# Hybrid windowed-pool and gated-convolution stream step with seven-product block matmuls

A Trainium2 kernel in raw Bass, and a series of changes to it. Each change is traced through the code, then its result is given.

The kernel normalises and transposes the input rows, then runs six phases of matrix products (`H0`, `H1`, `YA`, `YB`, `M0`, `M1`). Each output pair is built from seven block products on the tensor engine. The scalar engine rounds weights and operands to a high part, the vector engine subtracts to get the low part and forms the block sums, and both drain PSUM into `pb` tiles that rotate in rings. The sync queue loads weights, partial sums and next-phase operands, while Pool stores finished tiles, gates and block sums to DRAM scratch. Part of SBUF is an overlaid arena addressed by offset. Every hand-over between engines, including the reuse of arena bytes, is ordered by explicit semaphore counts.

## The inputs

The reference program's inputs, by name, type and shape:

~~~text
x_prompt: float32 [1, 1024, 2048]
x_sample: float32 [1, 64, 2048]
state_pool: float32 [1, 1, 15, 1024]
state_conv: float32 [1, 1, 2, 1024]
norm_g: float32 [1, 2048]
w_in: float32 [1, 2048, 10240]
b_gate: float32 [1, 4096]
w_pool_mix: float32 [1, 4, 256, 256]
pool_scale: float32 [1, 1024]
w_conv: float32 [1, 3, 1024]
w_proj_pool: float32 [1, 1024, 2048]
w_proj_conv: float32 [1, 1024, 2048]
w_out: float32 [1, 2048, 2048]
final_norm_g: float32 [2048]
~~~

## The kernel

This version passes the check below. Parts that the changes do not touch are left out, as marked.

~~~python
from contextlib import ExitStack
import concourse.bass as bass
from concourse import mybir
F32 = mybir.dt.float32
F32R = mybir.dt.float32r
ALU = mybir.AluOpType
ACT = mybir.ActivationFunctionType
P = 128
EPS = 1e-6
WINDOWS = (2, 4, 8, 16)
def bass_hybrid_stream_step(nc, x_prompt, x_sample, state_pool, state_conv, norm_g, w_in, b_gate,
                            w_pool_mix, pool_scale, w_conv, w_proj_pool, w_proj_conv, w_out,
                            final_norm_g, y_prompt, y_sample, new_pool_prompt, new_conv_prompt,
                            new_pool_sample, new_conv_sample):
    _, SEQ, D = x_prompt.shape
    DEC = x_sample.shape[1]
    E = w_proj_pool.shape[1]
    POOL_BUF = state_pool.shape[2]
    CONV_BUF = state_conv.shape[2]
    TAPS = w_conv.shape[1]
    GROUP = w_pool_mix.shape[2]
    HALO = POOL_BUF + CONV_BUF
    TOK = SEQ + DEC
    TH = TOK // 2
    HC = TH // 2
    A = 6 * P
    AH = A // 2
    B = TOK - A
    TT = -(-TOK // P)
    AT = A // P
    BT = -(-B // P)
    KD = D // P
    KE = E // P
    KQ = 4
    NG = E // GROUP
    R = 4
    assert KD == 4 * KQ and KE == 2 * KQ and NG == len(WINDOWS) and GROUP == 2 * P
    assert TH % 4 == 0 and TOK % P == DEC == BT * P - B
    NQ = 7
    TARGET = ((0, 0), (1, 1), (0, 1), (0, 1), (1, 1), (0, 0), (1, 0))
    XA, ZA, V, BG, CG, ZB, GA = (k * NG for k in range(7))
    GB = GA + 2 * NG
    ORDER, KIND = [], []
# ... lines 44 to 51 left out
    NIN = len(ORDER)
    NOUT = D // (2 * P)
    H0, H1, YA, YB, M0, M1 = range(6)
    SIZES = (NIN, NIN, NOUT, NOUT, NOUT, NOUT)
    FIRST = [sum(SIZES[:ph]) for ph in range(7)]
    NP = FIRST[6]
    NS = NQ * NP
    CONV0 = 4 * NG
    GB0 = 8 * NG
    NB = D // P
    def phase(g):
        return max(ph for ph in range(6) if FIRST[ph] <= g)
    def is_partial(g):
        return phase(g) in (H1, M1)
    ACT_Q = (0, 1, 2, 6)
# ... lines 67 to 76 left out
    def ring(g):
        ph = phase(g)
        if ph in (H0, H1):
            return (g - (ph == H1)) % 3
        return (g - FIRST[ph] + (ph in (YA, YB, M1))) % 2
    def position(g):
        ph = phase(g)
        return (g - FIRST[ph] + (ph in (H0, M0))) % SIZES[ph]
    def is_kept(g):
        return g + 1 in (FIRST[H1], FIRST[M1])
# ... lines 87 to 95 left out
    with ExitStack() as ctx:
        def sem(name):
            return ctx.enter_context(nc.semaphore(name))
        def tile(name, shape, dt=F32):
            return ctx.enter_context(nc.sbuf_tensor(name, [P, *shape], dt))
        OPS_B = NQ * KQ * 2 * TH * 4
        PB_B = 2 * TOK * 4
        XE_N = POOL_BUF + SEQ + POOL_BUF + DEC
        U_N = CONV_BUF + SEQ + CONV_BUF + DEC
        XE_B = -(-2 * XE_N * 4 // 32) * 32
        DS_B = 2 * 2 * HC * 4
# ... lines 107 to 111 left out
        ARENA = DS0 + PB_B
# ... lines 113 to 115 left out
        def at(name, offset, shape, dt=F32):
            n = 4
            for k in shape:
                n *= k
            assert offset + n <= ARENA, name
            return nc.alloc_sbuf_tensor_at(name, [P, *shape], dt, offset=base + offset)
# ... lines 122 to 151 left out
        OPM_B = NQ * KQ * 2 * AH * 4
# ... lines 153 to 170 left out
        NVEC = 2 * KD + KE + TAPS * KE
# ... lines 172 to 182 left out
        part = nc.dram_tensor("part", (NIN, P, 2 * TOK), F32, kind="Internal").ap()
        part_m = nc.dram_tensor("part_m", (NOUT, P, 2 * A), F32, kind="Internal").ap()
        gates = nc.dram_tensor("gates", (4 * NG, P, 2, TOK), F32, kind="Internal").ap()
        part_a = nc.dram_tensor("part_a", (NOUT, P, 2, TOK), F32, kind="Internal").ap()
        opq = {ph: nc.dram_tensor(f"opq{ph}", (P, 8, KQ, TH if ph < M0 else AH), F32, kind="Internal").ap()
               for ph in (H1, YA, YB, M0, M1)}
        raw_b = nc.dram_tensor("raw_b", (P, KD, B), F32, kind="Internal").ap()
        spill = nc.dram_tensor("spill", (A, D), F32, kind="Internal").ap()
        ps = [ctx.enter_context(nc.psum_tensor(f"ps{b}", [P, 2, 512], F32)) for b in range(4)]
        flat = [b[:, :, :].rearrange("p b n -> p (b n)") for b in ps]
        def bank(s):
            g, q = divmod(s, NQ)
            chain, other, third = g % 2, 1 - g % 2, 2
            k = third if q in (1, 3) else other if q == 5 else chain
            if phase(g) < M0:
                return k, (0, 1), HC
            return (1, (0,), AH) if q in (1, 3) else (0, (k,), AH)
        def psum(s):
            b, banks, n = bank(s)
            return ps[b][:, banks[0]:banks[-1] + 1, 0:n]
        def out_tile(g):
            return pb_first if g == 0 else pbm[ring(g)] if g >= FIRST[M0] else pb[ring(g)]
        def target(s):
            g, q = divmod(s, NQ)
            c, th = TARGET[q]
            _, banks, n = bank(s)
            w = n * len(banks)
            return out_tile(g)[:, c, th * w:(th + 1) * w].rearrange("p (b n) -> p b n", n=n)
        def operand(ph):
            return (ops, ops_raw) if ph < M0 else (opm, opm_raw)
        V_B, V_S, V_W = 0, 2 * KD, 2 * KD + KE
        def quarter(k):
            n = min(HC, SEQ - k * HC)
            yield 0, k * HC + POOL_BUF, n
            if n < HC:
                yield n, SEQ + 2 * POOL_BUF, HC - n
        def per_channel(c):
            return vec[:, c:c + 1]
        def f32(a):
            return a.bitcast(F32)
# ... lines 223 to 305 left out
        def weights_of(g, h):
            ph, j = phase(g), position(g)
            w, k0, c = {H0: lambda: (w_in, 0, ORDER[j]), H1: lambda: (w_in, E, ORDER[j]),
                        YA: lambda: (w_proj_pool, 0, j), YB: lambda: (w_proj_conv, 0, j),
                        M0: lambda: (w_out, 0, j), M1: lambda: (w_out, E, j)}[ph]()
            return w[0, k0:k0 + E, c * 2 * P:(c + 1) * 2 * P].rearrange("(kt h p) c -> h p kt c", h=2, p=P)[h]
        def raw_pair(m):
            return raw[:, m % 3, :].rearrange("p (kt c) -> p kt c", c=2 * P)
        def raw_block(g, c, h):
            return raw_pair(2 * g + h)[:, :, c * P:(c + 1) * P]
        def sb_of(g, q):
            return sb[:, (4 * g + q - 1) % 3, :].rearrange("p (kt c) -> p kt c", c=P)
# ... lines 318 to 328 left out
        NW = NS + 4 * NB
        def split_of(t, n):
            return t[:, n % R, :].rearrange("p (kt c) -> p kt c", c=P)
        def x_rows(t):
            return x_prompt[0, t * P:(t + 1) * P, :] if t < SEQ // P else x_sample[0]
        def y_rows(t):
            return y_prompt[0, t * P:(t + 1) * P, :] if t < SEQ // P else y_sample[0]
        def rows(t):
            return P if t < SEQ // P else DEC
        block = ctx.enter_context(nc.Block())
        SUMS = [(NQ * (FIRST[H0] + 4 + k) + 3, H1, k) for k in range(KQ)]
        SUMS += [(NQ * (FIRST[H1] + 4 * (k + 1)), YA, k) for k in range(KQ)]
        SUMS += [(NQ * (FIRST[H1] + CONV0 + 4 * (k + 1)) + 4, YB, k) for k in range(KQ)]
        SUMS += [(NQ * (FIRST[YB] + k + 1) + 1, (M0, M1)[k // KQ], k % KQ) for k in range(NOUT)]
        SUMS_AT = {s: e for e, (s, _, _) in enumerate(SUMS)}
        SUMMED = {ph: sum(p <= ph for _, p, _ in SUMS) for ph in range(6)}
        SOURCE = (0, 4, 5, 3, 6, 2, 7)
        def rounded_at(ph, o):
            return NQ * (FIRST[ph] - 1) + o + (1 if o < len(waiting[ph]) else 4)
        ROUNDED = {rounded_at(ph, o): (ph, o) for ph in range(H1, 6) for o in range(NQ)}
        SPLIT = {rounded_at(ph, o) + 1: (ph, o) for ph in range(H1, 6) for o in range(NQ)}
        h0_half = h0raw[:, :, :].rearrange("p (kt h) n -> p h kt n", h=2)
        h1_half = h1raw[:, :, :].rearrange("p (kt h) n -> p h kt n", h=2)
        B11, B12 = h0_half[:, 0, :, 0:TH], h0_half[:, 0, :, TH:TOK]
        B21, B22 = h0_half[:, 1, :, 0:TH], h0_half[:, 1, :, TH:TOK]
        T1, T2, T3, T4 = ops_raw[1][:, :, 1, :], ops_raw[2][:, :, 1, :], B12, t4[:, :, :]
        FIRST_SUMS = ((T1, B12, B11), (T2, B22, T1), (T4, B21, T2), (T3, B22, B12))
        FIRST_SOURCE = (B11, T1, T2, B22, T3, B21, T4)
        MADE = {1: 1, 2: 2, 6: 3, 4: 4}
        TURNED_0 = -(-TH // P)
        SETUP, SHARED = 4, 6
        stored_before = {}
        seen = [0, 0, 0]
        for g in range(FIRST[M1]):
            stored_before[g] = seen[ring(g)]
            seen[ring(g)] = stored_after[g]
        landed_after, n_landed = {}, [0, 0, 0]
        for g in range(NP):
            if is_partial(g) and not is_kept(g - 1):
                n_landed[ring(g)] += 16
                landed_after[g] = n_landed[ring(g)]
        def where(kind, i):
            return FIRST[H1] + [j for j in range(NIN) if KIND[j] == kind][i]
        def wait_product_drained(eng, s):
            if s in act_count:
                eng.wait_ge(act_drained, act_count[s])
            else:
                eng.wait_ge(dve_drained, dve_count[s])
        def wait_second_copied(eng, n):
            if n <= SHARED:
                eng.wait_ge(h1_copied, n)
            else:
                eng.wait_ge(h1_copied, SHARED)
                eng.wait_ge(h1_shared, n - SHARED)
        @block.sync
        def _(sp):
# ... lines 385 to 402 left out
            def load_partial(g):
                ph, j = phase(g), position(g)
                if ph == H1:
                    before = g - 3
                    kind, i = (KIND[j - 3], (j - 3 - CONV0) // 4) if j >= 3 else (None, 0)
                    if j < 3:
                        sp.wait_ge(pb_stored[ring(g)], stored_after[g - 4])
                    elif kind == "xa":
                        sp.wait_ge(dve_drained, dve_count[NQ * before + 6])
# ... lines 412 to 415 left out
                    else:
                        sp.wait_ge(pb_stored[ring(g)], stored_after[before])
                    sp.wait_ge(pb_stored[ring(j - 1)], stored_after[j - 1])
                    sp.dma_start(pb[ring(g)][:, :, :].rearrange("p c t -> p (c t)"), part[j]) \
                        .then_inc(pb_landed[ring(g)], 16)
                else:
                    if j == 1:
                        sp.wait_ge(pb_stored[ring(g)], stored_after[g - 3])
                    else:
                        sp.wait_ge(turned_back, 2 * (j - 2) + 2)
                    own = FIRST[M0] + j - 1
                    sp.wait_ge(pb_stored[ring(own)], stored_after[own])
                    sp.dma_start(pbm[ring(g)][:, :, :].rearrange("p c t -> p (c t)"), part_m[j]) \
                        .then_inc(pb_landed[ring(g)], 16)
            def load_operand(ph, o):
                if o < len(waiting[ph]):
                    if o == 0:
                        sp.wait_ge(tb_stored, 16 * SUMMED[ph])
                    if ph == YA:
                        for i in range(NG if o == 0 else 0):
                            w = where("za", i)
                            sp.wait_ge(pb_stored[ring(w)], stored_after[w])
                        sp.wait_ge(yb_made, 2 * NG)
                        sp.wait_ge(tb_stored, 16 * SUMMED[YB])
                    if ph == YB:
                        for i in range(NG if o == 0 else 0):
                            w = where("zb", i)
                            sp.wait_ge(pb_stored[ring(w)], stored_after[w])
                        sp.wait_ge(ops_lo, NQ * YA + o + 1)
                    if ph in (M0, M1):
                        for i in range(KQ if o == 0 else 0):
                            w = FIRST[YB] + (ph - M0) * KQ + i
                            sp.wait_ge(pb_stored[ring(w)], stored_after[w])
                        if ph == M0:
                            sp.wait_ge(ops_lo, NQ * YB + 1)
                        if o == 1:
                            sp.wait_ge(merged, 2 * NOUT)
                    dst = waiting[ph][o][:, :, :]
                else:
                    sp.wait_ge(product_done, NQ * (FIRST[ph] - 1) + o + 1)
                    dst = operand(ph)[1][o][:, :, 1, :]
                sp.dma_start(dst, opq[ph][:, SOURCE[o], :, :]).then_inc(ops_landed[o], 16)
            def load_blocks(kt):
                if kt == 0:
                    sp.wait_ge(h1_stored, 64)
                    sp.wait_ge(ops_lo, NQ)
                else:
                    sp.wait_ge(tb_made, 4 * kt)
                sp.dma_start(tb_in[:, :, :], opq[H1][:, 0:4, kt, :]).then_inc(tb_landed, 16)
            def load_gate(k, c):
                i = 2 * k + c
                if i < 2:
                    sp.wait_ge(pb_stored[2], stored_before_gates)
                else:
                    sp.wait_ge(gated, i - 1)
                w = FIRST[H1] + ORDER.index(GA + k)
                sp.wait_ge(pb_stored[ring(w)], stored_after[w])
                sp.dma_start(gate[c][:, :], gates[k, :, c, :]).then_inc(gate_landed[c], 16)
            stored_before_gates = max(stored_after[g] for g in range(FIRST[YA]) if ring(g) == 2)
            def load_first_branch(j, c):
# ... lines 476 to 478 left out
                else:
                    sp.wait_ge(merged, i - 1)
                w = FIRST[YA] + j
                sp.wait_ge(pb_stored[ring(w)], stored_after[w])
                sp.dma_start(ma[c][:, :], part_a[j, :, c, :]).then_inc(ma_landed[c], 16)
            def load_mix(i):
                if i > 0:
                    sp.wait_ge(mix_done, 4 * i)
                else:
                    sp.wait_ge(row_squared, TT)
                sp.dma_start(mix_raw[:, :, :], w_pool_mix[0, i].rearrange("(kt p) d -> p kt d", p=P)) \
                    .then_inc(mix_landed, 16)
            def load_x_columns(j):
                k = j % 2
                if j < 2:
                    sp.wait_ge(gated, 4 * NOUT)
                    sp.wait_ge(ops_lo, NQ * M1 + 2)
                else:
                    sp.wait_ge(spilled[k], 16 * (j // 2))
                    sp.wait_ge(squared, AT * (j - 1))
                src = x_prompt[0, 0:A, j * 2 * P:(j + 1) * 2 * P].rearrange("(t p) c -> p t c", p=P)
                sp.dma_start(xcol[k][:, :, :], src).then_inc(xcol_landed[k], 16)
            def load_last_tokens(c):
                if c == 0:
                    for k in range(2):
                        sp.wait_ge(pb_stored[k], stored_before[FIRST[M0] + k])
                sp.dma_start(opb_raw[c][:, :, 1, :], raw_b[:, c * KQ:(c + 1) * KQ, :]) \
                    .then_inc(opb_landed[c], 16)
            def load_final_g():
                sp.wait_ge(ops_lo, NQ * M1 + 2)
                sp.dma_start(fin_g[:, :], final_norm_g.rearrange("(a d) -> a d", a=1).broadcast_to([P, D])) \
                    .then_inc(fin_g_landed, 16)
            def load_last_rows():
                sp.wait_ge(product_done, NS - NQ + 2)
                for t in range(BT):
                    sp.dma_start(res[0:rows(AT + t), t, :], x_rows(AT + t)).then_inc(res_landed, 16)
            def load_final(t):
                if t < 2:
                    for k in range(2):
                        sp.wait_ge(spilled[k], 16 * (NOUT // 2))
                else:
                    sp.wait_ge(fin_stored[t % 2], 16 * (t // 2))
                sp.dma_start(fin[t % 2][:, :], spill[t * P:(t + 1) * P, :]).then_inc(fin_landed[t % 2], 16)
# ... lines 522 to 533 left out
            for s in range(NS):
# ... lines 535 to 550 left out
                if ph < M1 and g + 2 == FIRST[ph + 1] and q == 5:
                    for o in range(len(waiting[ph + 1])):
                        load_operand(ph + 1, o)
                if ph < M1 and g + 1 == FIRST[ph + 1] and q > len(waiting[ph + 1]):
                    load_operand(ph + 1, q - 1)
                if H0 < ph and j == 0 and q == 0:
# ... lines 557 to 578 left out
        def _(pool):
# ... lines 580 to 597 left out
            for i in (0, 2, 1, 3):
                kq, th = divmod(i, 2)
                wait_second_copied(pool, TT if th == 1 else TURNED_0)
                pool.dma_start(opq[H1][:, i, :, :], h1_half[:, kq, :, th * TH:(th + 1) * TH]).then_inc(h1_stored, 16)
            def store_sums(e):
                _, ph, kt = SUMS[e]
                pool.wait_ge(tb_made, 4 * e + 4)
                pool.dma_start(opq[ph][:, 4:8, kt, :], ts[ph][:, :, :]).then_inc(tb_stored, 16)
            def store_blocks(g, ph, kt):
                n = TH if ph < M0 else AH
                own = pb[ring(g)]
                pool.dma_start(opq[ph][:, 0, kt, :], own[:, 0, 0:n]).then_inc(pb_stored[ring(g)], 16)
                store_sums([(p, k) for _, p, k in SUMS].index((ph, kt)))
                pool.dma_start(opq[ph][:, 2:4, kt, :], own[:, 1, 0:2 * n].rearrange("p (b n) -> p b n", n=n)) \
                    .then_inc(pb_stored[ring(g)], 16)
            def whole_pair(g):
                for q in range(NQ):
                    if q >= 3:
                        wait_product_drained(pool, NQ * g + q)
            def store_pair(g):
                ph, j, k = phase(g), position(g), ring(g)
                if is_kept(g):
                    return
                if ph == H0:
                    whole_pair(g)
                    pool.dma_start(part[j], out_tile(g)[:, :, :].rearrange("p c t -> p (c t)")).then_inc(pb_stored[k], 16)
                if ph == H1 and KIND[j] == "gate":
                    i = ORDER[j] - GA
                    pool.wait_ge(gate_made, 2 * [x for x in range(NIN) if KIND[x] == "gate"].index(j) + 2)
                    pool.dma_start(gates[i], pb[k][:, :, :]).then_inc(pb_stored[k], 16)
                if ph == H1 and KIND[j] == "za":
                    i = ORDER[j] - ZA
                    pool.wait_ge(ya_made, 4 * i + 4)
                    store_blocks(g, YA, i)
                if ph == H1 and KIND[j] == "zb":
                    i = ORDER[j] - ZB
                    pool.wait_ge(yb_made, 2 * i + 2)
                    store_blocks(g, YB, i)
                if ph == YA:
                    pool.wait_ge(gated, 2 * j + 2)
                    pool.dma_start(part_a[j], pb[k][:, :, :]).then_inc(pb_stored[k], 16)
                if ph == YB:
                    pool.wait_ge(merged, 2 * j + 2)
                    store_blocks(g, (M0, M1)[j // KQ], j % KQ)
                    pool.dma_start(raw_b[:, 2 * j:2 * j + 2, :], pb[k][:, :, A:TOK]).then_inc(pb_stored[k], 16)
                if ph == M0:
                    whole_pair(g)
                    pool.dma_start(part_m[j], out_tile(g)[:, :, :].rearrange("p c t -> p (c t)")) \
                        .then_inc(pb_stored[k], 16)
                if ph == M1:
                    pool.wait_ge(summed, 2 * j + 2)
                    pool.dma_start(spill[:, j * 2 * P:(j + 1) * 2 * P].rearrange("(t p) c -> p t c", p=P),
                                   xcol[j % 2][:, :, :]).then_inc(spilled[j % 2], 16)
            def store_states():
                pool.wait_ge(states_copied, 1)
                r = 0
                for dst in (new_pool_prompt, new_pool_sample, new_conv_prompt, new_conv_sample):
                    n = dst.shape[2]
                    pool.dma_start(dst[0, 0], so[r:r + n, :]).then_inc(states_stored, 16)
                    r += n
            for s in range(NS):
                g, q = divmod(s, NQ)
                ph, j = phase(g), g - FIRST[phase(g)]
                if q == 0 and g > 0:
                    if not (phase(g - 1) == H1 and KIND[g - 1 - FIRST[H1]] in ("za", "zb")):
                        store_pair(g - 1)
                    if ph == H1 and 0 < j <= CONV0 and j % 4 == 0:
                        store_pair(g - 2)
                    if ph == YA and j == 1:
                        store_states()
                if q == 4 and ph == H1 and CONV0 < j <= GB0 and (j - CONV0) % 4 == 0:
                    store_pair(g - 1)
                if s - 2 in SUMS_AT and ph == H0:
                    store_sums(SUMS_AT[s - 2])
            store_pair(NP - 1)
            pool.wait_ge(norm_step, 2)
            nc.gpsimd.tensor_tensor(rstd[:, 0:AT], var[:, 0:AT], power[:, 0:AT], ALU.pow).then_inc(norm_step, 1)
            for t in range(AT):
                pool.wait_ge(fin_made, t + 1)
                pool.dma_start(y_rows(t), fin[t % 2][:, :]).then_inc(fin_stored[t % 2], 16)
            pool.wait_ge(norm_step, 5)
            nc.gpsimd.tensor_tensor(rstd[:, AT:TT], var[:, AT:TT], power[:, AT:TT], ALU.pow).then_inc(norm_step, 1)
            for k in range(2):
                pool.wait_ge(fin_stored[k], 16 * (AT // 2))
            pool.wait_ge(states_stored, 64)
        @block.tensor
        def _(pe):
            def product(s):
# ... lines 686 to 689 left out
                if j == 0:
                    pe.wait_ge(ops_lo, NQ * ph + q + 1)
                if s == 0:
                    pe.wait_ge(h0_copied, TT)
                    wait_second_copied(pe, TT)
                elif q == 0 and g > 0:
                    wait_product_drained(pe, s - 2)
                elif q == 1 and g > 0:
                    wait_product_drained(pe, s - 2 if g == FIRST[M0] else s - 5)
                elif q == 5 and g > 0:
                    wait_product_drained(pe, s - 6)
# ... lines 701 to 740 left out
            def turn_states():
                pe.wait_ge(pool_tails, 2 * NG)
                pe.wait_ge(conv_tails, 2 * NG)
                pe.wait_ge(ya_made, 4 * NG)
                for k in range(KE):
                    mm = nc.tensor.transpose(flat[3][0:2 * HALO, k * P:(k + 1) * P], tails[:, k, :], ident[:, :])
                mm.then_inc(states_turned, 1)
            def turn_back(j, c):
                pe.wait_ge(dve_drained, dve_count[NQ * (FIRST[M1] + j) + 5 + c])
                if j > 0:
                    pe.wait_ge(summed, 2 * j - 1 + c)
                for t in range(AT):
                    mm = nc.tensor.transpose(flat[2 + c][:, t * P:(t + 1) * P], out_tile(FIRST[M1] + j)[:, c, t * P:(t + 1) * P],
                                             ident[:, :])
                mm.then_inc(turned_back, 1)
# ... lines 756 to 766 left out
            for t in range(TT):
                if t == SETUP:
                    pe.wait_ge(rows_landed, 80)
                    pe.wait_ge(h0_copied, SETUP - 1)
                    nc.tensor.transpose(flat[0][:, 0:NVEC], vec_rows[0:NVEC, :], ident[0:NVEC, 0:NVEC]) \
                        .then_inc(setup_turned, 1)
# ... lines 773 to 810 left out
        def _(act):
            def split_hi(n):
                if n >= NW:
                    return
                is_sum, k, src = prep_source(n)
                if n >= R:
                    act.wait_ge(product_done, n - R + 1)
                if is_sum:
                    act.wait_ge(s_made, k)
                else:
                    act.wait_ge(raw_landed[k % 3], 16 * (k // 3 + 1))
                nc.scalar.activation(split_of(hi, n), src, ACT.Copy).then_inc(w_hi, 1)
            def drain(s):
# ... lines 824 to 826 left out
                if q == 0:
                    if g == FIRST[M0]:
                        act.wait_ge(ops_lo, NQ * M0 + 1)
                    elif stored_before[g] > 0:
                        act.wait_ge(pb_stored[ring(g)], stored_before[g])
                    if 0 < g < 3:
                        act.wait_ge(ops_lo, NQ)
                act.wait_ge(product_done, s + 1)
                nc.scalar.copy(target(s), psum(s)).then_inc(act_drained, 1)
            def operand_hi(ph, o):
                t, t_raw = operand(ph)
                act.wait_ge(ops_landed[o], 16 * ph)
                act.wait_ge(product_done, NQ * (FIRST[ph] - 1) + o + 1)
                src = waiting[ph][o][:, :, :] if o < len(waiting[ph]) else t_raw[o][:, :, 1, :]
                nc.scalar.copy(t[:, o, :, 0, :], src).then_inc(ops_hi, 1)
            def first_operand_hi(o):
                if o == 0:
                    act.wait_ge(x_turned, 2 * TURNED_0)
                    act.wait_ge(h0_copied, TURNED_0)
                if o == 3:
                    act.wait_ge(h0_copied, TT)
                if o == 4:
                    act.wait_ge(h1_stored, 64)
                if o in MADE:
                    act.wait_ge(t_made, MADE[o])
                nc.scalar.copy(ops[:, o, :, 0, :], FIRST_SOURCE[o]).then_inc(ops_hi, 1)
# ... lines 853 to 859 left out
            def input_post(j, q):
                before = j - 1
                for g, c in ((j, 0),) if q == 6 else ((before, 1),) if q == 0 and j > 0 else ():
# ... lines 863 to 868 left out
                    if KIND[g] == "zb":
                        act.wait_ge(conv_step, 6 * ((g - CONV0) // 4) + 6)
                        sigmoid(FIRST[H1] + g, c, zb_sig[:, c, :], None, zb_sigmoid)
                i, r = divmod(j, 4)
                if j < CONV0:
                    if r == 0 and q == 1:
                        if i > 0:
                            act.wait_ge(ds_lo, 4 * i)
                        else:
                            act.wait_ge(ops_lo, NQ * H1 + 1)
                        nc.scalar.copy(xe[:, :, 0:POOL_BUF], zero[:, :, :]).then_inc(halo_set, 1)
                        nc.scalar.copy(xe[:, :, POOL_BUF + SEQ:2 * POOL_BUF + SEQ],
                                       state[:, 2 * i:2 * i + 2, 0:POOL_BUF]).then_inc(halo_set, 1)
                    if r == 1 and q == 0:
                        act.wait_ge(dve_drained, dve_count[NQ * (FIRST[H1] + j - 1) + 6])
                        for k, c in enumerate((SEQ, POOL_BUF + SEQ + DEC)):
                            nc.scalar.copy(tails[:, 2 * i:2 * i + 2, k * POOL_BUF:(k + 1) * POOL_BUF],
                                           xe[:, :, c:c + POOL_BUF]).then_inc(pool_tails, 1)
                    if r == 2 and q == 1:
# ... lines 888 to 900 left out
                elif j < GB0:
                    i, r = divmod(j - CONV0, 4)
                    if r == 1 and q == 3:
                        if i == 0:
                            act.wait_ge(ds_lo, 4 * NG)
                        else:
                            act.wait_ge(zb_gated, 2 * i)
# ... lines 908 to 938 left out
            def copy_turned(t):
                r = rows(t)
                act.wait_ge(x_turned, 2 * t + 1)
                src = flat[2 * t % 4].rearrange("p (k n) -> p k n", n=P)[:, :, 0:r]
                nc.scalar.copy(h0raw[:, :, t * P:t * P + r], src).then_inc(h0_copied, 1)
                if t >= SHARED:
                    act.wait_ge(x_turned, 2 * t + 2)
                    src = flat[(2 * t + 1) % 4].rearrange("p (k n) -> p k n", n=P)[:, :, 0:r]
                    nc.scalar.copy(h1raw[:, :, t * P:t * P + r], src).then_inc(h1_shared, 1)
            for t in range(TT):
                r = rows(t)
                act.wait_ge(x_landed[t], 16)
                if t > 0:
                    act.wait_ge(row_squared, t)
                nc.scalar.activation(junk[0:r, :], xn[0:r, t, :], ACT.Square, accum_out=ssq[0:r, t:t + 1]) \
                    .then_inc(row_squared, 1)
                if t > 1:
                    copy_turned(t - 2)
            copy_turned(TT - 2)
            first_operand_hi(0)
            split_hi(0)
            copy_turned(TT - 1)
            split_hi(1)
            split_hi(2)
            for s in range(NS):
                g, q = divmod(s, NQ)
                ph, j = phase(g), g - FIRST[phase(g)]
                if s > 0:
                    drain(s - 1)
                split_hi(s + R - 1)
                if g == 0 and q < 6:
                    first_operand_hi(q + 1)
                if ph == H1:
# ... lines 972 to 1010 left out
        def _(dve):
            def split_lo(n):
                if n >= NW:
                    return
                _, _, src = prep_source(n)
                dve.wait_ge(w_hi, n + 1)
                nc.vector.tensor_tensor(split_of(lo, n), src, f32(split_of(hi, n)), ALU.subtract).then_inc(w_lo, 1)
            def weight_sum(n):
                g, q = divmod(n, NQ)
                if n >= NS or q not in (1, 2, 3, 4):
                    return
                m = 2 * g
                if q == 1:
                    for k in (m, m + 1):
                        dve.wait_ge(raw_landed[k % 3], 16 * (k // 3 + 1))
                    a, b, op = raw_block(g, 1, 0), raw_block(g, 1, 1), ALU.add
                elif q == 2:
                    dve.wait_ge(s_made, 4 * g + 1)
                    a, b, op = sb_of(g, 1), raw_block(g, 0, 0), ALU.subtract
                elif q == 3:
                    dve.wait_ge(s_made, 4 * g + 2)
                    a, b, op = raw_block(g, 0, 1), sb_of(g, 2), ALU.subtract
                else:
                    a, b, op = raw_block(g, 0, 0), raw_block(g, 1, 0), ALU.subtract
                nc.vector.tensor_tensor(sb_of(g, q), a, b, op).then_inc(s_made, 1)
# ... lines 1036 to 1057 left out
                        e0 = tok + POOL_BUF + (POOL_BUF if tok >= SEQ else 0)
                        each = nc.vector.tensor_tensor(xe[:, c, e0:e0 + n], ps[b][:, k, b0:b0 + n],
                                                       src[:, c, tok:tok + n], ALU.add)
                    each.then_inc(dve_drained, 1)
                else:
                    nc.vector.tensor_tensor(target(s), target(s), psum(s), ALU.add).then_inc(dve_drained, 1)
            def operand_lo(ph, o):
                t, t_raw = operand(ph)
                dve.wait_ge(ops_hi, NQ * ph + o + 1)
                src = waiting[ph][o][:, :, :] if o < len(waiting[ph]) else t_raw[o][:, :, 1, :]
                nc.vector.tensor_tensor(t[:, o, :, 1, :], src, f32(t[:, o, :, 0, :]), ALU.subtract).then_inc(ops_lo, 1)
            def first_operand_sum(k):
                dst, one, other = FIRST_SUMS[k]
                if k == 0:
                    dve.wait_ge(h0_copied, TT)
                    dve.wait_ge(x_turned, 2 * TT)
                if k in (1, 2):
                    dve.wait_ge(t_made, k)
                nc.vector.tensor_tensor(dst, one, other, ALU.subtract).then_inc(t_made, 1)
            def first_operand_lo(o):
                dve.wait_ge(ops_hi, o + 1)
                if o in (1, 2):
                    dve.wait_ge(t_made, o + 1)
                nc.vector.tensor_tensor(ops[:, o, :, 1, :], FIRST_SOURCE[o], f32(ops[:, o, :, 0, :]), ALU.subtract) \
                    .then_inc(ops_lo, 1)
            def block_sums(e, steps):
                _, ph, kt = SUMS[e]
# ... lines 1085 to 1090 left out
                if 0 in steps:
                    if e > 0:
                        dve.wait_ge(tb_stored, 16 * e)
                    if ph == H1:
                        dve.wait_ge(tb_landed, 16 * kt + 16)
                    if ph == YA:
                        dve.wait_ge(ya_made, 4 * kt + 4)
                    if ph == YB:
                        dve.wait_ge(yb_made, 2 * kt + 2)
                    if ph in (M0, M1):
                        dve.wait_ge(merged, 2 * ((ph - M0) * KQ + kt) + 2)
                        dve.wait_ge(ops_lo, NQ * YB + 2)
                for k, (d, one, other) in enumerate(((dst[:, 0, :], src[1], src[0]),
                                                     (dst[:, 2, :], src[3], src[1]),
                                                     (dst[:, 1, :], src[3], dst[:, 0, :]),
                                                     (dst[:, 3, :], src[2], dst[:, 1, :]))):
                    if k not in steps:
                        continue
                    if k == 2:
                        dve.wait_ge(tb_made, 4 * e + 1)
                    if k == 3:
                        dve.wait_ge(tb_made, 4 * e + 3)
                    nc.vector.tensor_tensor(d, one, other, ALU.subtract).then_inc(tb_made, 1)
            steps = [0]
            def window(i, k):
                w = WINDOWS[i]
                c, k = divmod(k, i + 2)
                if c == 0 and k == 0:
                    dve.wait_ge(halo_set, 2 * i + 2)
                    dve.wait_ge(dve_drained, dve_count[NQ * (FIRST[H1] + 4 * i) + 6])
                    if i > 0:
                        dve.wait_ge(za_gated, 2 * i)
                        dve.wait_ge(tb_stored, 16 * (SUMMED[H1] + i))
                    else:
                        dve.wait_ge(ops_lo, NQ * H1 + 2)
                if c == 1 and k == 0:
                    dve.wait_ge(diff_made, 2 * i + 1)
                n = 1 << k
                src = xe[:, c, :] if k == 0 else ws[:, (k - 1) % 2, :]
                if k > 0:
                    dve.wait_ge(window_step, steps[0])
                if k <= i:
                    nc.vector.tensor_tensor(ws[:, k % 2, 2 * n - 1:XE_N], src[:, 2 * n - 1:XE_N],
                                            src[:, n - 1:XE_N - n], ALU.add).then_inc(window_step, 1)
# ... lines 1135 to 1144 left out
            def gate_za(i, c):
                own = pb[ring(where("za", i))][:, c, :]
                dve.wait_ge(za_sigmoid, 2 * i + c + 1)
                nc.vector.scalar_tensor_tensor(own, own, per_channel(V_S + 2 * i + c), za_sig[:, c, :], ALU.mult,
                                               ALU.mult).then_inc(za_gated, 1)
            def diff_lo(i, k):
                dve.wait_ge(ds_hi, 4 * i + k + 1)
                for d0, e0, n in quarter(k):
                    each = nc.vector.tensor_tensor(ds[:, :, 1, d0:d0 + n], xe[:, :, e0:e0 + n],
                                                   f32(ds[:, :, 0, d0:d0 + n]), ALU.subtract)
                each.then_inc(ds_lo, 1)
            def mixed(i, k):
                own = pb[ring(where("za", i))][:, :, k * HC:(k + 1) * HC]
                dve.wait_ge(mix_done, 4 * i + k + 1)
                dve.wait_ge(za_gated, 2 * i + 2)
                nc.vector.tensor_tensor(own, own, ps[3][:, :, 0:HC], ALU.mult).then_inc(ya_made, 1)
            def conv_input(i, c):
                a, b = pb[ring(where("v", i))], pb[ring(where("cg", i))]
                dve.wait_ge(u_halo, 2 * i + 2)
                dve.wait_ge(dve_drained, dve_count[NQ * where("cg", i) + 5 + c])
                for tok, e0, n in ((0, CONV_BUF, SEQ), (SEQ, 2 * CONV_BUF + SEQ, DEC)):
                    each = nc.vector.tensor_tensor(u[:, c, e0:e0 + n], a[:, c, tok:tok + n], b[:, c, tok:tok + n],
# ... lines 1167 to 1178 left out
            def conv_gate(i, c):
                own = pb[ring(where("bg", i))]
                dve.wait_ge(conv_step, TAPS * (2 * i + c) + TAPS)
                dve.wait_ge(dve_drained, dve_count[NQ * where("bg", i) + 5 + c])
                for tok, e0, n in ((0, 0, SEQ), (SEQ, CONV_BUF + SEQ, DEC)):
                    each = nc.vector.tensor_tensor(cv[:, c, e0:e0 + n], cv[:, c, e0:e0 + n], own[:, c, tok:tok + n],
                                                   ALU.mult)
                each.then_inc(q_made, 1)
            def gate_zb(i, c):
                own = pb[ring(where("zb", i))][:, c, :]
                dve.wait_ge(zb_sigmoid, 2 * i + c + 1)
                nc.vector.tensor_tensor(own, own, zb_sig[:, c, :], ALU.mult).then_inc(zb_gated, 1)
# ... lines 1191 to 1242 left out
            def sum_columns(j, c):
                own = xcol[j % 2][:, :, c * P:(c + 1) * P]
                dve.wait_ge(turned_back, 2 * j + c + 1)
                dve.wait_ge(xcol_landed[j % 2], 16 * (j // 2 + 1))
                nc.vector.tensor_tensor(own, own, flat[2 + c][:, 0:A].rearrange("p (t n) -> p t n", n=P), ALU.add) \
                    .then_inc(summed, 1)
# ... lines 1249 to 1268 left out
            def copy_second(t):
                r = rows(t)
                dve.wait_ge(x_turned, 2 * t + 2)
                src = flat[(2 * t + 1) % 4].rearrange("p (k n) -> p k n", n=P)[:, :, 0:r]
                nc.vector.tensor_copy(h1raw[:, :, t * P:t * P + r], src).then_inc(h1_copied, 1)
            def variance(t):
                r = rows(t)
                dve.wait_ge(row_squared, t + 1)
                nc.vector.tensor_scalar(var[0:r, t:t + 1], ssq[0:r, t:t + 1], 1.0 / D, EPS, ALU.mult, ALU.add) \
                    .then_inc(var_made, 1)
# ... lines 1279 to 1285 left out
                nc.vector.scalar_tensor_tensor(xn[0:r, t, :], xn[0:r, t, :], rstd[0:r, t:t + 1], gbc[0:r, :],
                                               ALU.mult, ALU.mult).then_inc(x_scaled, 1)
                if 1 < t < SHARED + 2:
                    copy_second(t - 2)
                if t == SETUP:
                    dve.wait_ge(setup_turned, 2)
                    nc.vector.tensor_copy(vec[:, :], flat[0][:, 0:NVEC]).then_inc(setup_copied, 1)
                    nc.vector.tensor_copy(state[:, :, :], flat[0][:, 512:512 + 32 * KE].rearrange(
                        "p (j n) -> p j n", n=32)[:, :, 0:HALO]).then_inc(setup_copied, 1)
            first_operand_lo(0)
            split_lo(0)
            weight_sum(1)
            first_operand_sum(0)
            split_lo(1)
            weight_sum(2)
            first_operand_sum(1)
            split_lo(2)
            weight_sum(3)
            for s in range(NS):
                g, q = divmod(s, NQ)
                ph, j = phase(g), g - FIRST[phase(g)]
                if s > 0:
                    drain(s - 1)
                split_lo(s + R - 1)
                weight_sum(s + R)
                if g == 0 and q < 6:
                    first_operand_lo(q + 1)
# ... lines 1313 to 1361 left out
            dve.wait_ge(b_squared, BT * NB)
            nc.vector.reduce_sum(ssq[:, AT:TT], sums_b[:, :, :], mybir.AxisListType.X).then_inc(norm_step, 1)
            dve.wait_ge(norm_step, 4)
            nc.vector.tensor_scalar(var[:, AT:TT], ssq[:, AT:TT], 1.0 / D, EPS, ALU.mult, ALU.add) \
# ... lines 1366 to 1373 left out
_INS = ['x_prompt', 'x_sample', 'state_pool', 'state_conv', 'norm_g', 'w_in', 'b_gate', 'w_pool_mix',
        'pool_scale', 'w_conv', 'w_proj_pool', 'w_proj_conv', 'w_out', 'final_norm_g']
def kernel(**inputs):
# ... lines 1377 to 1382 left out
    for name in _INS:
        a = _np.ascontiguousarray(inputs[name])
        arrays[f"in_{name}_dram"] = a
        args.append(nc.dram_tensor(f"in_{name}_dram", a.shape, _mybir.dt.from_np(a.dtype), kind="ExternalInput").ap())
# ... lines 1387 to 1391 left out
    for i, shape in enumerate(outs):
        args.append(nc.dram_tensor(f"out_{i}_dram", tuple(shape), _mybir.dt.float32, kind="ExternalOutput").ap())
# ... lines 1394 to 1397 left out
~~~

## The check

Each version is built for the chip and then run in the instruction-level simulator with its race detector on. The run must end, and the outputs must be finite and agree with the reference within bounds. A version can fail by a data race (a PSUM bank conflict among them), a semaphore race, a deadlock, NaN or inf, wrong values, a read of memory that it has not written, or a refusal by the build. The simulator fills memory that was never written with NaN and refuses most reads of bytes that still belong to an earlier tile.

## Change 1, to the kernel above

~~~diff
--- before.py
+++ after.py
@@ -356,7 +356,7 @@
         FIRST_SOURCE = (B11, T1, T2, B22, T3, B21, T4)
         MADE = {1: 1, 2: 2, 6: 3, 4: 4}
         TURNED_0 = -(-TH // P)
-        SETUP, SHARED = 4, 6
+        SETUP, SHARED = 4, 4
         stored_before = {}
         seen = [0, 0, 0]
         for g in range(FIRST[M1]):
@@ -607,7 +607,6 @@
                 n = TH if ph < M0 else AH
                 own = pb[ring(g)]
                 pool.dma_start(opq[ph][:, 0, kt, :], own[:, 0, 0:n]).then_inc(pb_stored[ring(g)], 16)
-                store_sums([(p, k) for _, p, k in SUMS].index((ph, kt)))
                 pool.dma_start(opq[ph][:, 2:4, kt, :], own[:, 1, 0:2 * n].rearrange("p (b n) -> p b n", n=n)) \
                     .then_inc(pb_stored[ring(g)], 16)
             def whole_pair(g):
@@ -659,15 +658,15 @@
                 g, q = divmod(s, NQ)
                 ph, j = phase(g), g - FIRST[phase(g)]
                 if q == 0 and g > 0:
+                    if ph == H1 and 0 < j <= CONV0 and j % 4 == 0:
+                        store_pair(g - 2)
                     if not (phase(g - 1) == H1 and KIND[g - 1 - FIRST[H1]] in ("za", "zb")):
                         store_pair(g - 1)
-                    if ph == H1 and 0 < j <= CONV0 and j % 4 == 0:
-                        store_pair(g - 2)
                     if ph == YA and j == 1:
                         store_states()
                 if q == 4 and ph == H1 and CONV0 < j <= GB0 and (j - CONV0) % 4 == 0:
                     store_pair(g - 1)
-                if s - 2 in SUMS_AT and ph == H0:
+                if s - 2 in SUMS_AT:
                     store_sums(SUMS_AT[s - 2])
             store_pair(NP - 1)
             pool.wait_ge(norm_step, 2)
@@ -956,10 +955,9 @@
                     copy_turned(t - 2)
             copy_turned(TT - 2)
             first_operand_hi(0)
-            split_hi(0)
+            for n in range(R - 1):
+                split_hi(n)
             copy_turned(TT - 1)
-            split_hi(1)
-            split_hi(2)
             for s in range(NS):
                 g, q = divmod(s, NQ)
                 ph, j = phase(g), g - FIRST[phase(g)]
@@ -1292,15 +1290,14 @@
                     nc.vector.tensor_copy(vec[:, :], flat[0][:, 0:NVEC]).then_inc(setup_copied, 1)
                     nc.vector.tensor_copy(state[:, :, :], flat[0][:, 512:512 + 32 * KE].rearrange(
                         "p (j n) -> p j n", n=32)[:, :, 0:HALO]).then_inc(setup_copied, 1)
+            weight_sum(1)
             first_operand_lo(0)
-            split_lo(0)
-            weight_sum(1)
+            for n in range(R - 1):
+                split_lo(n)
+                if n + 2 < R:
+                    weight_sum(n + 2)
             first_operand_sum(0)
-            split_lo(1)
-            weight_sum(2)
             first_operand_sum(1)
-            split_lo(2)
-            weight_sum(3)
             for s in range(NS):
                 g, q = divmod(s, NQ)
                 ph, j = phase(g), g - FIRST[phase(g)]
~~~

The change lowers SHARED to 4, groups the first weight splits and sums on both engines, swaps two store_pair calls, and moves every store_sums from store_blocks to the step given by SUMS_AT. Two things are to be checked: whether block_sums has finished reading a pb tile before pb_stored allows its refill, and whether each SUMS entry is stored once where its tb_made count is reachable.

Six kinds of `NG` blocks and `4 * NG` gates give `FIRST[H1]` = 40. Entry 4 of `SUMS` is `(YA, 0)`: `block_sums` waits for `ya_made >= 4`, then subtracts blocks of the za tile of pair 42, which lies in `pb[2]`. Pool's `store_blocks` also starts at `ya_made >= 4` and raises `pb_stored[2]` twice. The removed call stood between its two stores, and `pool.wait_ge(tb_made, 4 * e + 4)` kept the second behind all four subtractions.

The refill for pair 45 has `before` = 42 and also uses ring 2. It waits on `pb_stored[2]` and, for the source `part[5]`, on `pb_stored[1]`. Neither count now waits for entry 4's subtractions, so this DMA may overwrite `pb[2]` while the vector engine is still in its first subtraction.

`SUMS` has 20 entries at rising steps, 31 to 673, and Pool calls `store_sums(e)` once, two steps later, below `NS` = 784. Each entry adds four to `tb_made`, which matches `4 * e + 4`. The unordered write to `pb[2]` is what breaks.

Verdict: it fails with a data race.

Result: the version failed with a data race.

~~~text
RaceCondition: Single-core race (core 0)
WRITE(pb2_59) without proper synchronization with prior op READ(pb2_59) which is DVE instruction #723, but this WRITE is only synchronized with DVE instructions through #722. The current op is SDMA packets on HWDGE queue of SP (qSPDynamicHW) engines 0,1,2,3,4,5,6,7,8,9,10,11,12,13,14,15 (#117 on engine 0).
Prior Instruction I-27588 : DVE TensorTensor wait:S[ya_made]>=4 out=[dt.float32@ts2_77_set:[[2176, 128], [1, 544]]] in=[dt.float32@pb2_59_set+544:[[2176, 128], [1, 544]], dt.float32@pb2_59_set:[[2176, 128], [1, 544]]] op=AluOpType.subtract  update:S[tb_made]++1
[cut]
~~~

## Change 2, to the kernel above

~~~diff
--- before.py
+++ after.py
@@ -356,7 +356,7 @@
         FIRST_SOURCE = (B11, T1, T2, B22, T3, B21, T4)
         MADE = {1: 1, 2: 2, 6: 3, 4: 4}
         TURNED_0 = -(-TH // P)
-        SETUP, SHARED = 4, 6
+        SETUP, SHARED = 4, 4
         stored_before = {}
         seen = [0, 0, 0]
         for g in range(FIRST[M1]):
@@ -956,10 +956,9 @@
                     copy_turned(t - 2)
             copy_turned(TT - 2)
             first_operand_hi(0)
-            split_hi(0)
+            for n in range(R - 1):
+                split_hi(n)
             copy_turned(TT - 1)
-            split_hi(1)
-            split_hi(2)
             for s in range(NS):
                 g, q = divmod(s, NQ)
                 ph, j = phase(g), g - FIRST[phase(g)]
~~~

The change lowers SHARED from 6 to 4 and has the scalar engine run its first three split_hi calls before copy_turned(TT - 1). Two things are to be checked: whether the s_made counts those split_hi calls need are reached without the vector engine first waiting for h0_copied to reach TT, and whether wait_second_copied covers every h1raw copy under the new SHARED.

`weight_sum(1)` and `weight_sum(2)` each add one to `s_made`, so rounding the second sum in `split_hi(2)` needs `s_made >= 2`. The scalar queue is now `split_hi(0)`, `split_hi(1)`, `split_hi(2)`, then `copy_turned(TT - 1)`. The vector queue is unchanged: `split_lo(0)`, `weight_sum(1)`, `first_operand_sum(0)`, `split_lo(1)`, `weight_sum(2)`.

`first_operand_sum(0)` opens with `dve.wait_ge(h0_copied, TT)`. The scalar engine has run `copy_turned` for 0 to `TT - 2`, so `h0_copied` is `TT - 1`, and the missing increment is in `copy_turned(TT - 1)`. That call is queued behind `split_hi(2)`, which waits for `s_made` = 2 while it stands at 1. `weight_sum(2)` would raise it, but is queued behind `first_operand_sum(0)`. Each engine waits for work behind the other's wait, and neither moves.

With `SHARED` = 4 the vector engine copies tiles 0 to 3 and the scalar engine copies from 4 on. `wait_second_copied` asks for `h1_copied >= 4` and `h1_shared >= n - 4`, so the counting holds. The circle over `s_made` and `h0_copied` remains.

Verdict: it deadlocks.

Result: the version deadlocked.

~~~text
DeadlockException: Deadlock detected!
simulate(): machine quiescent with 11 timeline(s) still parked — deadlock:
  Core 0: ACT waits for DVE, DVE waits for ACT.
  Core 0: ACT is stuck at I-22225 (Activation, kernel.py:822): s_made (Sem128) is 1 and must be >= 2. DVE I-26064 (TensorTensor, kernel.py:1034) would add 1, but comes 3 instructions after I-26059, where DVE is stuck; 446 more instructions would add to it.
  Core 0: DVE is stuck at I-26059 (EventSemaphore, just before kernel.py:1075): h0_copied (Sem120) is 8 and must be >= 9. ACT I-22227 (TensorCopy, kernel.py:943) would add 1, but comes 1 instruction after I-22225, where ACT is stuck.
[cut]
~~~

## Change 3, to the kernel above

~~~diff
--- before.py
+++ after.py
@@ -356,7 +356,7 @@
         FIRST_SOURCE = (B11, T1, T2, B22, T3, B21, T4)
         MADE = {1: 1, 2: 2, 6: 3, 4: 4}
         TURNED_0 = -(-TH // P)
-        SETUP, SHARED = 4, 6
+        SETUP, SHARED = 4, 4
         stored_before = {}
         seen = [0, 0, 0]
         for g in range(FIRST[M1]):
@@ -956,10 +956,9 @@
                     copy_turned(t - 2)
             copy_turned(TT - 2)
             first_operand_hi(0)
-            split_hi(0)
+            for n in range(R - 1):
+                split_hi(n)
             copy_turned(TT - 1)
-            split_hi(1)
-            split_hi(2)
             for s in range(NS):
                 g, q = divmod(s, NQ)
                 ph, j = phase(g), g - FIRST[phase(g)]
@@ -1292,15 +1291,14 @@
                     nc.vector.tensor_copy(vec[:, :], flat[0][:, 0:NVEC]).then_inc(setup_copied, 1)
                     nc.vector.tensor_copy(state[:, :, :], flat[0][:, 512:512 + 32 * KE].rearrange(
                         "p (j n) -> p j n", n=32)[:, :, 0:HALO]).then_inc(setup_copied, 1)
+            weight_sum(1)
             first_operand_lo(0)
-            split_lo(0)
-            weight_sum(1)
+            for n in range(R - 1):
+                split_lo(n)
+                if n + 2 < R:
+                    weight_sum(n + 2)
             first_operand_sum(0)
-            split_lo(1)
-            weight_sum(2)
             first_operand_sum(1)
-            split_lo(2)
-            weight_sum(3)
             for s in range(NS):
                 g, q = divmod(s, NQ)
                 ph, j = phase(g), g - FIRST[phase(g)]
~~~

The change lowers SHARED to 4, runs the first three split_hi calls before copy_turned(TT - 1), and moves the first weight_sum and split_lo calls ahead of first_operand_sum(0). Two things are to be checked: whether no start-up wait on s_made, w_hi or h0_copied depends on work queued behind it, and whether wait_second_copied still covers every h1raw copy its callers need.

The vector queue now runs `weight_sum(1)`, `first_operand_lo(0)`, `split_lo(0)`, `weight_sum(2)`, `split_lo(1)`, `weight_sum(3)`, `split_lo(2)`, and then `first_operand_sum(0)`. `weight_sum(1)` needs only `raw_landed`. `first_operand_lo(0)` needs the first `ops_hi`, whose scalar copy waits for `h0_copied >= TURNED_0`, not `TT`. The splits alternate: `split_hi(1)` needs `s_made` = 1, from the first call; `split_hi(2)` needs 2, from `weight_sum(2)`, which itself waits only for 1. `split_lo(n)` needs `w_hi >= n + 1`, from a split already releasable.

Thus the scalar engine passes all three splits and reaches `copy_turned(TT - 1)`, which makes `h0_copied` equal `TT`. Only after its own splits does the vector engine ask for that count in `first_operand_sum(0)`. No wait points backwards.

With `SHARED` = 4, `1 < t < SHARED + 2` gives vector copies 0 to 3, and `t >= SHARED` gives scalar copies from 4 to `TT - 1`. For `n = TT`, `wait_second_copied` asks for `h1_copied >= 4` and `h1_shared >= TT - 4`, exactly these counts; for `TURNED_0` it covers the same prefix.

Verdict: it passes the check.

Result: the version passed the check.

## Change 4, on top of change 3

~~~diff
--- before.py
+++ after.py
@@ -607,7 +607,6 @@
                 n = TH if ph < M0 else AH
                 own = pb[ring(g)]
                 pool.dma_start(opq[ph][:, 0, kt, :], own[:, 0, 0:n]).then_inc(pb_stored[ring(g)], 16)
-                store_sums([(p, k) for _, p, k in SUMS].index((ph, kt)))
                 pool.dma_start(opq[ph][:, 2:4, kt, :], own[:, 1, 0:2 * n].rearrange("p (b n) -> p b n", n=n)) \
                     .then_inc(pb_stored[ring(g)], 16)
             def whole_pair(g):
@@ -659,10 +658,10 @@
                 g, q = divmod(s, NQ)
                 ph, j = phase(g), g - FIRST[phase(g)]
                 if q == 0 and g > 0:
+                    if ph == H1 and 0 < j <= CONV0 and j % 4 == 0:
+                        store_pair(g - 2)
                     if not (phase(g - 1) == H1 and KIND[g - 1 - FIRST[H1]] in ("za", "zb")):
                         store_pair(g - 1)
-                    if ph == H1 and 0 < j <= CONV0 and j % 4 == 0:
-                        store_pair(g - 2)
                     if ph == YA and j == 1:
                         store_states()
                 if q == 4 and ph == H1 and CONV0 < j <= GB0 and (j - CONV0) % 4 == 0:
~~~

The change removes the store_sums call from store_blocks and runs store_pair(g - 2) before store_pair(g - 1) in H1. Two things are to be checked: whether every SUMS entry still has a store_sums call, so that tb_stored reaches each count waited for, and whether pb_stored is raised only after block_sums has read the pb tile it releases.

`SUMS` has 20 entries. With the call gone from `store_blocks`, the remaining caller is `if s - 2 in SUMS_AT and ph == H0:`, which serves steps 33, 40, 47 and 54. Only the four H1 entries are stored and `tb_stored` ends at 64. `window(1, 0)` waits for `16 * (SUMMED[H1] + i)` = 80, which would block forever.

An earlier fault stands at the za tile of pair 42 in `pb[2]`. `block_sums` for entry 4 needs `tb_stored >= 64` and `ya_made >= 4`, so it runs and reads that tile. `store_blocks` starts on the same `ya_made` and raises `pb_stored[2]` twice, with no `tb_made` wait between. The refill for pair 45 (`before` = 42, ring 2) waits on `pb_stored[2]`, and on `pb_stored[1]` for `part[5]`. That chain never passes through the subtractions, so the DMA may overwrite `pb[2]` during the first of them.

Before its `tb_stored` wait, `window(1, 0)` waits for the drain of product 314, and a deadlock shows only when nothing can move. The refill's counts are met before then, so the race is reached first.

Verdict: it fails with a data race.

Result: the version failed with a data race.

~~~text
RaceCondition: Single-core race (core 0)
WRITE(pb2_59) without proper synchronization with prior op READ(pb2_59) which is DVE instruction #723, but this WRITE is only synchronized with DVE instructions through #722. The current op is SDMA packets on HWDGE queue of SP (qSPDynamicHW) engines 0,1,2,3,4,5,6,7,8,9,10,11,12,13,14,15 (#117 on engine 0).
Prior Instruction I-27556 : DVE TensorTensor wait:S[ya_made]>=4 out=[dt.float32@ts2_77_set:[[2176, 128], [1, 544]]] in=[dt.float32@pb2_59_set+544:[[2176, 128], [1, 544]], dt.float32@pb2_59_set:[[2176, 128], [1, 544]]] op=AluOpType.subtract  update:S[tb_made]++1
[cut]
~~~

## Change 5, to the kernel above

~~~diff
--- before.py
+++ after.py
@@ -1099,7 +1099,7 @@
                         dve.wait_ge(yb_made, 2 * kt + 2)
                     if ph in (M0, M1):
                         dve.wait_ge(merged, 2 * ((ph - M0) * KQ + kt) + 2)
-                        dve.wait_ge(ops_lo, NQ * YB + 2)
+                        dve.wait_ge(ops_lo, NQ * YB + NQ)
                 for k, (d, one, other) in enumerate(((dst[:, 0, :], src[1], src[0]),
                                                      (dst[:, 2, :], src[3], src[1]),
                                                      (dst[:, 1, :], src[3], dst[:, 0, :]),
@@ -1122,7 +1122,7 @@
                         dve.wait_ge(za_gated, 2 * i)
                         dve.wait_ge(tb_stored, 16 * (SUMMED[H1] + i))
                     else:
-                        dve.wait_ge(ops_lo, NQ * H1 + 2)
+                        dve.wait_ge(ops_lo, NQ * H1 + NQ)
                 if c == 1 and k == 0:
                     dve.wait_ge(diff_made, 2 * i + 1)
                 n = 1 << k
~~~

The change raises the ops_lo counts that block_sums awaits for M0 and M1, and that the first window awaits, to all NQ operands of the phase. Two things are to be checked: whether the vector engine issues all NQ operand_lo calls of that phase before reaching each wait, and whether no load or rounding those calls need depends on tb_made or window_step increments behind the wait.

In `window(0, 0)` the raised wait follows `dve.wait_ge(dve_drained, dve_count[NQ * (FIRST[H1] + 4 * i) + 6])`, the drain of product 286. The tensor engine ran that product, with `j == 0` and `q` = 6, after `ops_lo >= NQ * ph + q + 1` = 14, which is the new count. `SPLIT` places H1's last `operand_lo` at step 284, while the vector loop drains product 286 at step 287. In `block_sums` the wait follows `merged >= 2` or more. Pool stores the finished tile of pair 88 on that count, so product 622 is in it, and that product waited for `ops_lo >= 28`, equal to `NQ * YB + NQ`. `SPLIT` ends YB at step 620.

H1 loads need `tb_stored >= 64`, entries 0 to 3, and `product_done`. YB loads need 192, entries 0 to 11, with `ops_lo` no higher than 21 and the zb stores of H1. The guarded sums are entries 12 to 19. `operand_hi` waits on `ops_landed` and `product_done`, never on `window_step`. Each raised count is met when its wait is reached.

Verdict: it passes the check.

Result: the version passed the check.

## Change 6, on top of change 3

~~~diff
--- before.py
+++ after.py
@@ -667,7 +667,7 @@
                         store_states()
                 if q == 4 and ph == H1 and CONV0 < j <= GB0 and (j - CONV0) % 4 == 0:
                     store_pair(g - 1)
-                if s - 2 in SUMS_AT and ph == H0:
+                if s - 2 in SUMS_AT:
                     store_sums(SUMS_AT[s - 2])
             store_pair(NP - 1)
             pool.wait_ge(norm_step, 2)
~~~

The change drops the `ph == H0` condition, so the pool loop calls store_sums two steps after any step in SUMS_AT. Two things are to be checked: whether each SUMS entry is stored exactly once, counting the call in store_blocks, so that tb_stored at 16 * e means e stored entries, and whether block_sums rewrites ts only after every store reading it has completed.

Entry 4 of `SUMS` is `(YA, 0)` at step 7 * 44 = 308. At that step Pool runs `store_pair(42)`, and its `store_blocks` calls `store_sums(4)`. At step 310 the test `s - 2 in SUMS_AT` is now true as well, so `store_sums(4)` is issued again. Both calls wait only for `tb_made >= 20`, already met by the first. Both DMAs write `opq[YA][:, 4:8, 0, :]` from `ts[YA]`.

The only `tb_stored` count known to Pool there is the 64 that `block_sums` awaited for `e` = 4; the first store raises it to 80, and the second does not wait for that. The Trainium skill's page "DMA: Bandwidth & Descriptors" states that sharing a queue does not order two DMAs. The two writes of the same `opq` bytes are unordered.

The counting fails too: entry 4 now brings 32 increments. `block_sums(5)` waits for 80, which a mixture of both stores can reach, and may then rewrite `ts` while one store still reads it. That comes at step 336, after the unordered write at step 310.

Verdict: it fails with a data race.

Result: the version failed with a data race.

~~~text
RaceCondition: Single-core race (core 0)
WRITE(opq2) without proper synchronization with prior op WRITE(opq2) that updates tb_stored to 80, but this WRITE only waited on tb_stored >= 64. Both are SDMA packets (numbered per (queue, engine) ring, over the whole run, in the order their producers registered them): prior is packets on SWDGE queue 0 (qPoolDynamic) engines 0,1,2,3,4,5,6,7,8,9,10,11,12,13,14,15 (#50 on engine 0); current is packets on SWDGE queue 0 (qPoolDynamic) engines 0,1,2,3,4,5,6,7,8,9,10,11,12,13,14,15 (#52 on engine 0): same ring (engine 0), but no packet from #50 up to (not including) #52 carries DMB or WB, and a bit [cut]
[cut]
~~~
